# A change to a kernel

A Trainium2 kernel in raw Bass. Each change is traced through the code before it is run; then its result is given, and at the end why.

## The inputs

From the reference program:

~~~python
D_MODEL = 1024
BATCH = 1
SEQ = 256
DEPTH = 2
HEAD_DIM = 64
ROPE_THETA = 10000.0
NORM_EPS = 1e-6
N_MIXERS = 2
N_MOD = 6
A_Q_HEADS = D_MODEL // HEAD_DIM
A_KV_HEADS = A_Q_HEADS // 4
A_RADIUS = 128
B_GROUPS = ((128, 1), (512, 4), (2048, 16))
B_HEADS = D_MODEL // (2 * HEAD_DIM)
N_EXPERTS = 16
N_EXPERT_GROUPS = 4
TOP_K = 2
D_EXPERT = D_MODEL // 2
N_A_LAYERS = (DEPTH + 1) // 2
N_B_LAYERS = DEPTH // 2
kernel_name = 'hybrid_window_dilated_moe_encoder'
_drawn_inputs = setup_inputs
def setup_inputs(seed: int = 0) -> dict:
    key = jax.random.key(seed)
    ks = jax.random.split(key, 18)
    def nrm(k, shape, scale):
        return jax.random.normal(k, shape, jnp.float32) * scale
    x = nrm(ks[0], (BATCH, SEQ, D_MODEL), 1.0)
    c = nrm(ks[1], (BATCH, D_MODEL), 1.0)
    positions = jnp.arange(SEQ, dtype=jnp.int32)[None, :] + jax.random.randint(ks[2], (BATCH, 1), 0, 4096, dtype=jnp.int32)
    ada_w = nrm(ks[3], (DEPTH, D_MODEL, N_MOD * D_MODEL), 0.5 * D_MODEL ** -0.5)
    ada_b = nrm(ks[4], (DEPTH, N_MOD * D_MODEL), 0.02)
    norm_mix_g = 1.0 + nrm(ks[5], (DEPTH, D_MODEL), 0.05)
    norm_ffn_g = 1.0 + nrm(ks[6], (DEPTH, D_MODEL), 0.05)
    a_w_qkv = nrm(ks[7], (N_A_LAYERS, D_MODEL, (A_Q_HEADS + 2 * A_KV_HEADS) * HEAD_DIM), D_MODEL ** -0.5)
    a_w_o = nrm(ks[8], (N_A_LAYERS, A_Q_HEADS * HEAD_DIM, D_MODEL), (A_Q_HEADS * HEAD_DIM) ** -0.5)
    a_sink = nrm(ks[9], (N_A_LAYERS, A_Q_HEADS), 1.0)
    b_w_qkv = nrm(ks[10], (N_B_LAYERS, D_MODEL, len(B_GROUPS) * 3 * B_HEADS * HEAD_DIM), D_MODEL ** -0.5)
    b_w_o = nrm(ks[11], (N_B_LAYERS, B_HEADS * HEAD_DIM, D_MODEL), (B_HEADS * HEAD_DIM) ** -0.5)
    router_w = nrm(ks[12], (D_MODEL, N_EXPERTS), D_MODEL ** -0.5)
    router_bias = nrm(ks[13], (N_EXPERTS,), 0.01)
    exp_w_gate = nrm(ks[14], (DEPTH, N_EXPERTS, D_MODEL, D_EXPERT), D_MODEL ** -0.5)
    exp_w_up = nrm(ks[15], (DEPTH, N_EXPERTS, D_MODEL, D_EXPERT), D_MODEL ** -0.5)
    exp_w_down = nrm(ks[16], (DEPTH, N_EXPERTS, D_EXPERT, D_MODEL), D_EXPERT ** -0.5)
    final_norm_g = 1.0 + nrm(ks[17], (D_MODEL,), 0.05)
    return {'x': x, 'c': c, 'positions': positions, 'ada_w': ada_w, 'ada_b': ada_b,
            'norm_mix_g': norm_mix_g, 'norm_ffn_g': norm_ffn_g,
            'a_w_qkv': a_w_qkv, 'a_w_o': a_w_o, 'a_sink': a_sink,
            'b_w_qkv': b_w_qkv, 'b_w_o': b_w_o,
            'router_w': router_w, 'router_bias': router_bias,
            'exp_w_gate': exp_w_gate, 'exp_w_up': exp_w_up, 'exp_w_down': exp_w_down,
            'final_norm_g': final_norm_g}
def setup_inputs(seed=0):
    import zlib
    import numpy as np
    out = dict(_drawn_inputs(seed))
    spreads = {}
    factors = {'a_sink': 8.0}
    for name, (base, spread) in spreads.items():
        noise = np.random.default_rng([zlib.crc32(name.encode()), seed]).standard_normal(out[name].shape)
        drawn = base * np.exp(spread * noise) if base else spread * noise
        out[name] = __import__('jax').numpy.asarray(drawn.astype(out[name].dtype))
    for name, factor in factors.items():
        out[name] = (out[name] * factor).astype(out[name].dtype)
    return out
~~~

## The kernel

This version passes the check below. Parts that the changes do not touch are left out, as marked.

~~~python
from contextlib import ExitStack
import numpy as np
import concourse.bass as bass
from concourse import mybir
ALU = mybir.AluOpType
ACT = mybir.ActivationFunctionType
F32 = mybir.dt.float32
I32 = mybir.dt.int32
AX_X = mybir.AxisListType.X
P = 128
S, D = 256, 1024
NT = S // P
KD = D // P
HD = 64
HALF = HD // 2
A_HEADS, A_KV = 16, 4
B_HEADS, B_GRPS = 8, 3
E, GRP = 16, 4
# ... lines 19 to 23 left out
X_BLOCKS = S * TOP_K // C - 1
# ... lines 25 to 27 left out
SCALE = float(HD) ** -0.5
# ... lines 29 to 34 left out
IDENT, ONES, TRI, IOTA, INVF = 0, P, 2 * P, 3 * P, 3 * P + S
N_CONST = INVF + HALF
def token_of_row():
    t = np.arange(S).reshape(S // 16, 4, 4)
    return t.transpose(2, 1, 0).reshape(S)
def constants():
# ... lines 41 to 44 left out
    c[:, IOTA:IOTA + S] = np.arange(S)
    c[:, INVF:] = (10000.0 ** (-np.arange(0, HD, 2) / HD)).astype(np.float32)
# ... lines 47 to 51 left out
    full = np.stack([gap[:P], gap[P:]], 1)
    parts = [full <= 128, full <= 64, (own % 4 == 0) & (own <= 64 * 4), (own % 16 == 0) & (own <= 64 * 16)]
    m = np.concatenate([p.reshape(P, -1) for p in parts], 1)
    return np.where(m, 0.0, -1e30).astype(np.float32)
# ... lines 56 to 62 stand in the diff
    order += [("qkv", 1, 0)]
    for j in range(4):
        order += [("qkv", 1, 1 + j), ("ada", 1, 1, j)]
    order += [("qkv", 1, 5), ("qkv", 1, 6), ("ada", 1, 2, 0), ("ada", 1, 2, 1)]
    order += [("qkv", 1, 7), ("ada", 1, 2, 2), ("ada", 1, 2, 3), ("qkv", 1, 8), ("wo", 1, 0)]
    order += [("moe", 1, j) for j in range(3 * E)]
    return order
# ... lines 70 to 76 stand in the diff
def plan_heads():
    return [(0, 0, h, False) for h in range(A_HEADS)] + \
           [(1, g, h, g > 0) for g in range(B_GRPS) for h in range(B_HEADS)]
HEADS = plan_heads()
RUNS = {(0, 0): (range(0, 6), range(0, 16)),
# ... lines 82 to 90 stand in the diff
GATHERS = PAIRS + 1
def ropes_before(u):
    return sum(k != "v" for _, _, _, k in UNITS[:u])
def v_copies_before(u):
    return sum("v" in k for _, _, _, k in UNITS[:u])
class Own:
    def __init__(self, eng, sem):
        self.eng, self.sem, self.n, self.turn = eng, sem, 0, 0
    def __call__(self, ins):
        self.n += 1
        ins.then_inc(self.sem, 1)
        self.eng.wait_ge(self.sem, self.turn + self.n)
def build(nc, x, c, positions, ada_w, ada_b, norm_mix_g, norm_ffn_g, a_w_qkv, a_w_o, a_sink, b_w_qkv,
          b_w_o, router_w, router_bias, exp_w_gate, exp_w_up, exp_w_down, final_norm_g, const, mask, out):
    ctx = ExitStack()
    with ctx:
# ... lines 107 to 114 left out
        hT = sb("hT", [P, KD, S])
# ... lines 116 to 118 left out
        cos2 = sb("cos2", [P, NT, HD])
        sin2 = sb("sin2", [P, NT, HD])
# ... lines 121 to 130 left out
        pwT = sb("pwT", [P, S])
        x_part = sb("x_part", [P, KD * C])
        x_xg = x_part[:, :].rearrange("p (k s) -> p k s", s=C)
        x_pwT = sb("x_pwT", [P, S])
# ... lines 135 to 143 left out
        sink = sb("sink", [P, A_HEADS])
# ... lines 145 to 153 left out
        ps = ctx.enter_context(nc.psum_tensor("ps", [P, 8, 512], F32))
        ident = cst[:, IDENT:IDENT + P]
        ones = cst[:, ONES:ONES + P]
        tri = cst[:, TRI:TRI + P]
        def area(at, n):
            return shared[:, at:at + n]
        qT_all = area(0, 2048).rearrange("p (c t) -> p c t", t=S)
        kT_0 = area(2048, 1024).rearrange("p (c t) -> p c t", t=S)
        vv_0 = area(3072, 1024).rearrange("p (t n) -> p t n", t=NT)
        kT_1 = yxg[:, 0:1024].rearrange("p (c t) -> p c t", t=S)
        vv_1 = yxg[:, 1024:2048].rearrange("p (t n) -> p t n", t=NT)
        def qkv_of(layer, group):
            if layer == 0:
                return qT_all, kT_0, vv_0
            return qT_all[:, 4 * (group % 2):4 * (group % 2) + 4, :], (kT_0, kT_1)[group % 2], (vv_0, vv_1)[group % 2]
        pT = [area(6144 + 512 * b, 512) for b in range(2)]
        o_all = area(7168, 3072)
        msk = area(10240, N_MASK)
        STEPS = B_GRPS * B_HEADS
        nm = area(11776, STEPS * NT).rearrange("p (s t) -> p s t", t=NT)
        den = area(11824, STEPS * NT).rearrange("p (s t) -> p s t", t=NT)
        esk = area(11872, A_HEADS * NT).rearrange("p (s t) -> p s t", t=NT)
        mx = area(11904, NT)
        aw = area(11906, 3 * STEPS * NT).rearrange("p (j s t) -> p j s t", j=3, t=NT)
        rt = area(0, 320).rearrange("p (j n) -> p j n", j=10)
        rr = area(320, 128).rearrange("p (j n) -> p j n", j=4)
        xb = area(448, 144).rearrange("p (j n) -> p j n", j=6)
        xcmp = area(592, 2 * X_BLOCKS * E).rearrange("p (j n) -> p j n", j=2)
        xsum = area(816, 4 * X_BLOCKS).rearrange("p (j n) -> p j n", j=4)
        slot_raw = area(848, NT * E).rearrange("p (t e) -> p t e", e=E)
        rw_gain = x_part[:, 0:KD * E].rearrange("p (k e) -> p k e", e=E)
        rw_shift = x_part[:, KD * E:2 * KD * E].rearrange("p (k e) -> p k e", e=E)
        shift_sum = x_part[:, 2 * KD * E:2 * KD * E + E]
        shift_row = x_part[:, 2 * KD * E + E:2 * KD * E + 2 * E]
        oA = o_all[:, 0:2048].rearrange("p (t n) -> p t n", t=NT)
# ... lines 189 to 204 stand in the diff
        junk = area(4096, 2048).rearrange("p (t n) -> p t n", t=NT)
        xT = hT
        x_gate, x_up, x_down = (area(SLOT * j, SLOT) for j in range(3))
        ang, turns, raw, k1, k2 = (area(7168 + 64 * j, 64) for j in range(5))
        ct = area(7488, 2 * KD).rearrange("p (j k) -> p j k", j=2)
# ... lines 210 to 221 left out
        projected, rope_read, roped = sem("projected"), sem("rope_read"), sem("roped")
        v_copied, qk_turned, qk_copied = sem("v_copied"), sem("qk_turned"), sem("qk_copied")
        scored, masked, negmax, exped = sem("scored"), sem("masked"), sem("negmax"), sem("exped")
        sink_exped, p_turned, pT_copied = sem("sink_exped"), sem("p_turned"), sem("pT_copied")
        pv_done, o_copied = sem("pv_done"), sem("o_copied")
# ... lines 227 to 246 left out
            eng.wait_ge(landed[n % RING], 16 * (n // RING + 1))
        def last_use(name):
            kind, layer = name[0], name[1]
# ... lines 250 to 256 stand in the diff
            return (gate_done, up_done, down_done)[part], pairs * (1, 1, 2)[part]
        def source(name):
            kind, layer = name[0], name[1]
# ... lines 260 to 263 left out
            if kind == "qkv":
# ... lines 265 to 278 left out
        def rows_of(dram, q):
            return dram.rearrange("(a b c) d -> c b a d", a=S // 16, b=4, c=4)[q]
        def extra_block_count(eng, layer):
# ... lines 282 to 288 stand in the diff
            def load(name):
                n = LOAD[name]
                if n >= RING:
                    sp.wait_ge(*last_use(ORDER[n - RING]))
                t = slot_of(name)
                width = {"ada": 2048, "qkv": 512, "wo": D}[name[0]]
                sp.dma_start(as_chunks(t, width), source(name)).then_inc(landed[n % RING], 16)
# ... lines 296 to 316 left out
            for n in range(LOAD[("moe", 0, 0)]):
                load(ORDER[n])
                if ORDER[n] == ("qkv", 0, 1):
                    sp.dma_start(msk, mask).then_inc(s_mask, 16)
            load_experts(0)
            for n in range(LOAD[("qkv", 1, 0)], LOAD[("moe", 1, 0)]):
# ... lines 323 to 330 left out
        def _(act):
            act.wait_ge(s_c, 16)
            act.activation(ct[:, 0], cc[:, :], ACT.Exp, scale=-1.0).then_inc(c_exp, 1)
            pos_rows = positions.rearrange("o (a b c) -> c b a o", a=S // 16, b=4, c=4)
# ... lines 335 to 349 left out
            def rotary_tables():
                act.wait_ge(angles, 2)
                for t in range(NT):
                    cols = slice(t * HALF, (t + 1) * HALF)
                    act.activation(cos2[:, t, 0:HALF], ang[:, cols], ACT.Sin).then_inc(tables, 1)
                    act.activation(cos2[:, t, HALF:HD], ang[:, cols], ACT.Sin).then_inc(tables, 1)
                    act.activation(sin2[:, t, HALF:HD], turns[:, cols], ACT.Sin).then_inc(tables, 1)
# ... lines 357 to 370 left out
            def modulate(layer):
                act.wait_ge(mod_read, PIECES[layer, 0] + 1)
                for b in (1, 3):
                    act.wait_ge(xn_turned, 4 * layer + b + 1)
                    for k in (2 * b, 2 * b + 1):
                        act.activation(hT[:, k, :], ps[:, b, (k % 2) * S:(k % 2 + 1) * S], ACT.Identity,
                                       bias=colm[:, layer, 1, k:k + 1], scale=colm[:, layer, 0, k:k + 1])\
                           .then_inc(hT_act, 1)
            def norm_before_ffn(layer):
                n = 2 * layer + 1
                fetch_sqrt()
                for t in range(NT):
                    act.wait_ge(x_updated, 2 * n + t - 1)
                    act.activation(junk[:, t], xs[:, t], ACT.Square, accum_out=ss[:, t:t + 1]).then_inc(squared, 1)
                    if t == 0:
                        for b in range(2):
                            act.wait_ge(x_turned, 4 * layer + b + 1)
                            act.activation(xT[:, 4 * b:4 * b + 4, 0:P], ps[:, b, :].rearrange("p (k t) -> p k t", t=P),
                                           ACT.Copy).then_inc(xT_act, 1)
                act.wait_ge(var_ready, n + 1)
                act.activation(std[:, :], ss[:, :], ACT.Sqrt).then_inc(std_ready, 1)
            def copy_v(u):
                layer, chunk, t, kind = UNITS[u]
                vv = qkv_of(layer, chunk // 3)[2]
                act.wait_ge(projected, u + 1)
                if kind == "kv":
                    act.wait_ge(rope_read, ropes_before(u) + 1)
                    src, dst = ps[:, 6 + u % 2, 256:512], vv[:, t, 0:256]
                else:
                    src, dst = ps[:, 6 + u % 2, :], vv[:, t, :]
                act.activation(dst, src, ACT.Copy).then_inc(v_copied, 1)
            def copy_qk(u):
                layer, chunk, t, kind = UNITS[u]
                qT, kT, _ = qkv_of(layer, chunk // 3)
                r = ropes_before(u)
                act.wait_ge(qk_turned, r + 1)
                if kind == "q":
                    first = 4 * chunk if layer == 0 else 0
# ... lines 409 to 415 stand in the diff
                if u % 6 and UNITS[u - 1][3] != "v":
                    copy_qk(u - 1)
                if u % 6 == 5 and UNITS[u][3] != "v":
                    copy_qk(u)
            def copy_pT(s):
                narrow = HEADS[s][3]
                act.wait_ge(p_turned, s + 1)
# ... lines 423 to 429 stand in the diff
            def heads(steps, between, side):
                for s in steps:
                    layer, group, h, narrow = HEADS[s]
                    width = P if narrow else S
                    col = group * B_HEADS + h
                    if s - steps[0] in side:
                        side[s - steps[0]]()
# ... lines 437 to 445 stand in the diff
                           .then_inc(exped, 1)
                    if layer == 0:
                        act.activation(esk[:, h, :], nm[:, col, :], ACT.Exp, bias=sink[:, h:h + 1])\
                           .then_inc(sink_exped, 1)
                    if s - steps[0] in between:
                        unit(between[s - steps[0]])
                copy_pT(steps[-2])
                copy_pT(steps[-1])
            def copy_oT(layer):
                for b in (range(4) if layer == 0 else range(2)):
                    if b % 2:
                        act.wait_ge(o_turned, (0, 4)[layer] + b + 1)
                        act.activation(oT[:, 2 * b:2 * b + 2, :], ps[:, b, :].rearrange("p (c t) -> p c t", t=S),
                                       ACT.Copy).then_inc(oT_act, 1)
            def experts(layer):
# ... lines 461 to 464 left out
                def pair(i, first):
# ... lines 466 to 468 left out
                    act.activation(aT[:, :, :].rearrange("p f s -> p (f s)"), ps[:, 2, :], ACT.Copy).then_inc(aT_ready, 1)
                    if not first:
                        act.wait_ge(scattered, i * 4 + 4 * q0)
                    for h in range(2):
                        act.wait_ge(down_done, i * 2 + (2 * q0 + h + 1))
                        act.activation(ye[:, 512 * h:512 * h + 512], ps[:, 4 + h, :], ACT.Copy).then_inc(y_copied, 1)
# ... lines 475 to 481 left out
            def extra_block():
# ... lines 483 to 485 left out
                act.activation(aT[:, :, 0:C], ps[:, 2, 0:KF * C].rearrange("p (f s) -> p f s", s=C), ACT.Copy)\
                   .then_inc(e_aT, 1)
                act.wait_ge(e_down, blocks)
                act.activation(x_ye[0:C, :], ps[0:C, 4, :], ACT.Copy)
                act.activation(x_ye[C:P, :], ps[C:P, 5, :], ACT.Copy).then_inc(e_y, 1)
                act.reg_add(blocks, blocks, 1)
# ... lines 492 to 500 stand in the diff
            norm(2)
            gate_bias(1, 2)
            modulate(1)
            for u in RUNS[1, 0][0]:
                unit(u)
            for g in range(B_GRPS):
                heads(RUNS[1, g][1], units_between(g), {4: lambda: next_gate_bias(1)} if g == 1 else {})
# ... lines 508 to 518 left out
            act.activation(yacc[:, 1], yacc[:, 1], ACT.Copy, scale=rstd[:, 1:2]).then_inc(out_act, 1)
        @block.gpsimd
        def _(pool):
            blocks = pool.alloc_register("pool_blocks")
            pool.reg_mov(blocks, 1)
            for layer in range(2):
# ... lines 525 to 531 left out
                with pool.Fori(0, X_BLOCKS) as b:
                    with pool.If(blocks_here > b):
# ... lines 534 to 536 left out
                        for part, dst in enumerate((x_gate, x_up, x_down)):
                            pool.dma_start(as_chunks(dst, D if part == 2 else F), expert_source(layer, e, part))\
                                .then_inc(e_landed, 16)
        @block.vector
        def _(dve):
# ... lines 542 to 544 left out
            def sign(ins, s, value):
                ins.then_inc(s, 1)
                dve.wait_ge(s, value)
# ... lines 548 to 550 left out
            sign(dve.tensor_tensor(sc[:, :], cc[:, :], ct[:, 0], ALU.mult), c_silu, 1)
            def rotary_angles():
# ... lines 553 to 557 left out
                for dst, lead in ((ang, 0.25), (turns, 0.0)):
# ... lines 559 to 561 left out
                    own(dve.scalar_tensor_tensor(dst, k1, -TWO_PI_HI, raw, ALU.mult, ALU.add))
                    own(dve.scalar_tensor_tensor(k2, k1, -TWO_PI_MID, dst, ALU.mult, ALU.add))
                    own(dve.scalar_tensor_tensor(dst, k1, -TWO_PI_LO, k2, ALU.mult, ALU.add))
                    own(dve.tensor_scalar(k2, dst, lead * 2 * np.pi, PI_SAFE, ALU.add, ALU.min))
                    dve.tensor_scalar(dst, k2, -PI_SAFE, None, ALU.max).then_inc(angles, 1)
# ... lines 567 to 582 left out
            def mod(layer, part):
                n = PIECES[layer, part]
                dve.wait_ge(mod_out, n + 1)
                if n == 0:
                    dve.wait_ge(s_misc, 144)
                b = ps[:, mod_bank(layer, part, 0), :]
                if part == 0:
                    own(dve.tensor_tensor(colt[:, :], b[:, KD:2 * KD], colb[:, layer, 1], ALU.add))
                    dve.tensor_tensor(colm[:, layer, 1], b[:, 0:KD], colb[:, layer, 0], ALU.add)
                    sign(dve.scalar_tensor_tensor(colm[:, layer, 0], colt[:, :], 1.0, colg[:, layer, 0], ALU.add,
                                                  ALU.mult), mod_read, n + 1)
                elif part == 1:
                    sign(dve.tensor_tensor(colm[:, layer, 3], b[:, 0:KD], colb[:, layer, 3], ALU.add), mod_read, n + 1)
                else:
                    own(dve.tensor_tensor(colt[:, :], b[:, 0:KD], colb[:, layer, 4], ALU.add))
                    sign(dve.scalar_tensor_tensor(colm[:, layer, 2], colt[:, :], 1.0, colg[:, layer, 1], ALU.add,
                                                  ALU.mult), mod_read, n + 1)
            def gate(layer, part, halves=(0, 1)):
                n = PIECES[layer, part]
                dve.wait_ge(s_bias, 16 * (2 * layer + part))
                for h in halves:
                    dve.wait_ge(mod_out, n + 2 + h)
                    sign(dve.tensor_tensor(gate_b[:, 512 * h:512 * h + 512], ps[:, mod_bank(layer, part, 1 + h), :],
                                           bias_b[:, 512 * h:512 * h + 512], ALU.add), mod_read, n + 2 + h)
            def norm(n):
                dve.wait_ge(squared, 2 * n + 2)
                sign(dve.tensor_scalar(ss[:, :], ss[:, :], 1.0 / D, EPS, ALU.mult, ALU.add), var_ready, n + 1)
# ... lines 610 to 616 left out
            def modulate(layer):
                for b in (0, 2):
                    dve.wait_ge(xn_turned, 4 * layer + b + 1)
                    for k in (2 * b, 2 * b + 1):
                        dve.tensor_scalar(hT[:, k, :], ps[:, b, (k % 2) * S:(k % 2 + 1) * S],
                                          colm[:, layer, 0, k:k + 1], colm[:, layer, 1, k:k + 1],
                                          ALU.mult, ALU.add).then_inc(hT_dve, 1)
            def project(units, side):
                for u in units:
                    rope(u)
                    for job in side.get(u - units[0], ()):
                        job()
            def rope(u):
                layer, chunk, t, kind = UNITS[u]
# ... lines 631 to 635 left out
                n = 256 if kind == "kv" else 512
                hn = n // HD
                b = ps[:, 6 + u % 2, 0:n]
                b3 = b.rearrange("p (h d) -> p h d", d=HD)
                r2 = rope2[:, 0:n].rearrange("p (h d) -> p h d", d=HD)
                dve.wait_ge(projected, u + 1)
                own(dve.tensor_tensor(rope1[:, 0:n].rearrange("p (h d) -> p h d", d=HD), b3,
                                      cos2[:, t].unsqueeze(1).to_broadcast([P, hn, HD]), ALU.mult))
                own(dve.tensor_tensor(r2[:, :, 0:HALF], b3[:, :, HALF:HD],
                                      sin2[:, t, 0:HALF].unsqueeze(1).to_broadcast([P, hn, HALF]), ALU.mult))
                sign(dve.tensor_tensor(r2[:, :, HALF:HD], b3[:, :, 0:HALF],
                                       sin2[:, t, HALF:HD].unsqueeze(1).to_broadcast([P, hn, HALF]), ALU.mult),
# ... lines 648 to 650 left out
                if kind == "kv":
                    dup = roped_sb[r % 2].rearrange("p (j two d) -> p j two d", two=2, d=HD)
                    a, bb = (z[:, 0:n].rearrange("p (j d) -> p j d", d=HD) for z in (rope1, rope2))
                    own(dve.tensor_tensor(dup[:, :, 0], a, bb, ALU.add))
                    sign(dve.tensor_tensor(dup[:, :, 1], a, bb, ALU.add), roped, r + 1)
                else:
                    sign(dve.tensor_tensor(roped_sb[r % 2], rope1, rope2, ALU.add), roped, r + 1)
            def take_o(s):
# ... lines 659 to 665 stand in the diff
                    own(dve.reciprocal(esk[:, h], den[:, h]))
                    dve.tensor_tensor(oA[:, :, HD * h:HD * h + HD], src,
                                      esk[:, h].unsqueeze(2).to_broadcast([P, NT, HD]), ALU.mult).then_inc(o_copied, 1)
# ... lines 669 to 675 stand in the diff
                    col = group * B_HEADS + h
# ... lines 677 to 699 stand in the diff
                dve.tensor_tensor(rw_gain, rw[:, :, :], colm[:, layer, 2].unsqueeze(2).to_broadcast([P, KD, E]), ALU.mult)
                own(dve.tensor_tensor(rw_shift, rw[:, :, :], colm[:, layer, 3].unsqueeze(2).to_broadcast([P, KD, E]),
                                      ALU.mult))
                dve.reduce_sum(shift_sum, rw_shift.rearrange("p k e -> p e k"), AX_X).then_inc(shift_summed, 1)
                for b in (range(4) if layer == 0 else range(2)):
                    if b % 2 == 0:
                        dve.wait_ge(o_turned, (0, 4)[layer] + b + 1)
                        dve.tensor_copy(oT[:, 2 * b:2 * b + 2, :], ps[:, b, :].rearrange("p (c t) -> p c t", t=S))\
                           .then_inc(oT_dve, 1)
                for job in side:
                    job()
                for n in range(4):
# ... lines 712 to 717 left out
                    if h == 1:
                        sign(ins, x_updated, 4 * layer + t + 1)
            def ranks(values, n):
                for j in range(4):
                    cmp = rr[:, j, 0:4 * n].rearrange("p (g i) -> p g i", i=4)
                    one = values[:, :, j:j + 1]
                    if j < 3:
                        dve.tensor_tensor(cmp[:, :, j + 1:4], one.to_broadcast([P, n, 3 - j]), values[:, :, j + 1:4],
                                          ALU.is_ge)
                    ins = dve.tensor_tensor(cmp[:, :, 0:j + 1], one.to_broadcast([P, n, j + 1]), values[:, :, 0:j + 1],
# ... lines 728 to 731 left out
            def route(layer):
# ... lines 733 to 759 left out
                sign(dve.scalar_tensor_tensor(s3, rr[:, 0, :].rearrange("p (g i) -> p g i", i=4), 1.5,
# ... lines 761 to 767 left out
                gate(layer, 2)
                if layer == 0:
                    mod(1, 0)
# ... lines 771 to 774 left out
            def list_extra_blocks(layer):
# ... lines 776 to 787 left out
                past, before = (xcmp[:, j].rearrange("p (b e) -> p b e", e=E) for j in range(2))
# ... lines 789 to 825 left out
            def experts(layer):
# ... lines 827 to 832 left out
                def pair(i, first):
# ... lines 834 to 844 left out
                    dve.tensor_copy(pwT[:, :], ps[:, 3, 0:S]).then_inc(pwT_ready, 1)
# ... lines 846 to 849 left out
                with dve.Fori(1, PAIRS) as i:
                    own.turn = (i - 1) * per
# ... lines 852 to 855 left out
                own.turn = 0
                own.n = static + per * (PAIRS - 1)
            blocks = dve.alloc_register("dve_blocks")
            steps = dve.alloc_register("dve_steps")
            dve.reg_mov(blocks, 1)
            dve.reg_mov(steps, 0)
            def extra_block(layer, b):
                def link(ins):
                    ins.then_inc(e_dve, 1)
                    dve.reg_add(steps, steps, 1)
                    dve.wait_ge(e_dve, steps)
                e = dve.value_load(blk[0:1, layer, bass.ds(b, 1)], min_val=0, max_val=E - 1)
                start = dve.value_load(blk[0:1, layer, bass.ds(b + X_BLOCKS, 1)], min_val=C, max_val=S - C)
# ... lines 869 to 878 left out
                dve.tensor_copy(x_pwT[:, :], ps[:, 3, 0:S]).then_inc(e_xg, 1)
# ... lines 880 to 891 left out
            def ffn_out(layer):
# ... lines 893 to 897 left out
                for n in range(4):
# ... lines 899 to 906 left out
                    else:
                        sign(ins, x_updated, 4 * layer + t + 3)
            def ffn(layer):
                n = 2 * layer + 1
                for b in range(2):
                    dve.wait_ge(x_turned, 4 * layer + b + 3)
                    dve.tensor_copy(xT[:, 4 * b:4 * b + 4, P:S], ps[:, 2 + b, :].rearrange("p (k t) -> p k t", t=P))\
# ... lines 914 to 919 left out
            def ada_jobs(layer, part, *ks):
                return [lambda k=k: ada(layer, part, k) for k in ks]
# ... lines 922 to 925 left out
            rotary_angles()
            for k in range(2, KD):
                ada(0, 0, k)
# ... lines 929 to 939 stand in the diff
            normalize().then_inc(xn_ready, 1)
            modulate(1)
            project(RUNS[1, 0][0], {n + 2: ada_jobs(1, 1, n) for n in range(4)})
            jobs = {step: ada_jobs(1, 1, 4 + n) for n, step in enumerate((1, 3, 4, 5))}
            jobs[7] = [lambda: mod(1, 1), lambda: gate(1, 1, (0,))]
            heads(RUNS[1, 0][1], units_between(0), jobs)
            gate(1, 1, (1,))
            heads(RUNS[1, 1][1], units_between(1), {n: ada_jobs(1, 2, n) for n in range(KD)})
            heads(RUNS[1, 2][1], {}, {})
# ... lines 949 to 953 left out
            for g in range(B_GRPS):
# ... lines 955 to 957 left out
            sign(ins, merge_in, 1)
# ... lines 959 to 963 left out
            for g in range(B_GRPS):
                own(dve.tensor_tensor(grp(aw[:, 2], g), grp(aw[:, 0], g), z, ALU.mult))
            dve.wait_ge(o_copied, len(HEADS))
            for g in range(B_GRPS):
                for t in range(NT):
                    o = oB[:, g, t].rearrange("p (h d) -> p h d", d=HD)
                    own(dve.tensor_tensor(o, o, grp(aw[:, 2], g)[:, :, t:t + 1].to_broadcast([P, B_HEADS, HD]), ALU.mult))
# ... lines 971 to 979 left out
            sign(dve.tensor_scalar(ss[:, :], ss[:, :], 1.0 / D, EPS, ALU.mult, ALU.add), var_ready, 5)
            dve.wait_ge(std_ready, 5)
            sign(dve.reciprocal(rstd[:, :], std[:, :]), rstd_ready, 1)
# ... lines 983 to 985 left out
        def _(pe):
            def mod(layer, part, piece):
                n = PIECES[layer, part]
                sums = acc_b if (layer, part) == (1, 0) else acc[:, :]
                b = ps[:, mod_bank(layer, part, piece), :]
                if piece == 0:
                    pe.wait_ge(ada_read, 12 * layer + 4 * part + 4)
                if n + piece >= 1 and (layer, part) != (1, 0) and (part, piece) != (2, 2):
                    pe.wait_ge(mod_read, n + piece)
                if piece == 0:
                    at = {0: 0, 1: D, 2: 0}[part]
                    for j in range(2 if part == 0 else 1):
                        v = sums[:, at + D * j:at + D * j + D].rearrange("p (n k) -> p n k", k=KD)
                        for k in range(KD):
                            ins = pe.matmul(b[:, KD * j + k:KD * j + k + 1], v[:, :, k], ones[:, 0:1], start=True, stop=True)
                else:
                    at = {1: 0, 2: D}[part] + 512 * (piece - 1)
                    ins = pe.matmul(b, ones, sums[:, at:at + 512], start=True, stop=True)
                ins.then_inc(mod_out, 1)
            def turn_xn(n):
                for b in range(4):
                    if b == 0:
                        pe.wait_ge(xn_ready, n + 1)
                    for k in (2 * b, 2 * b + 1):
                        for t in range(NT):
                            ins = pe.transpose(ps[:, b, (k % 2) * S + t * P:(k % 2) * S + (t + 1) * P], xn[:, t, k, :], ident)
                    ins.then_inc(xn_turned, 1)
            def turn_x(layer, t):
                pe.wait_ge(x_updated, 4 * layer + t + 1)
                x3 = xs[:, t].rearrange("p (n k) -> p n k", k=KD)
                for k in range(KD):
                    ins = pe.transpose(ps[:, 2 * t + k // 4, (k % 4) * P:(k % 4 + 1) * P], x3[:, :, k], ident)
# ... lines 1018 to 1022 left out
                                    stop=k == KD - 1)
                return ins
            def turn(u):
                if UNITS[u][3] == "v":
# ... lines 1027 to 1039 stand in the diff
                name = ("qkv", layer, chunk)
                if t == 0:
                    arrived(pe, name)
                if u >= 2:
                    pe.wait_ge(rope_read, ropes_before(u - 1))
                    if v_copies_before(u - 1):
                        pe.wait_ge(v_copied, v_copies_before(u - 1))
                w = as_chunks(slot_of(name), 512)
                for k in range(KD):
                    ins = pe.matmul(ps[:, 6 + u % 2, :], hT[:, k, t * P:(t + 1) * P], w[:, k, :], start=k == 0,
                                    stop=k == KD - 1)
                ins.then_inc(projected, 1)
                if u % 6:
                    turn(u - 1)
                if u % 6 == 5:
                    turn(u)
            def score(s):
                layer, group, h, narrow = HEADS[s]
                qT, kT, _ = qkv_of(layer, group)
# ... lines 1059 to 1095 stand in the diff
                        for kt in range(NT):
                            ins = pe.matmul(o, pT[s % 2][:, kt * S + t * P:kt * S + (t + 1) * P], vv[:, kt, vc:vc + HD],
                                            start=kt == 0, stop=kt == NT - 1)
                ins.then_inc(pv_done, 1)
            def heads(steps, between, side):
                for s in steps:
                    score(s)
                    if s >= steps[0] + 2:
                        turn_p(s - 2)
                    if s >= steps[0] + 3:
                        p_times_v(s - 3)
                    if s - steps[0] in between:
                        unit(between[s - steps[0]])
                    if s - steps[0] in side:
                        side[s - steps[0]]()
                turn_p(steps[-2])
                p_times_v(steps[-3])
                turn_p(steps[-1])
                p_times_v(steps[-2])
                p_times_v(steps[-1])
            def mix_out(layer):
                n_ch = (8, 4)[layer]
                mod(layer, 2, 0)
                o = oA if layer == 0 else oB[:, 0]
                if layer == 0:
                    pe.wait_ge(o_copied, A_HEADS)
                else:
                    pe.wait_ge(o_ready, 1)
                for b in range(n_ch // 2):
                    for ch in (2 * b, 2 * b + 1):
                        for t in range(NT):
                            ins = pe.transpose(ps[:, b, (ch % 2) * S + t * P:(ch % 2) * S + (t + 1) * P],
                                               o[:, t, P * ch:P * ch + P], ident)
# ... lines 1129 to 1144 left out
            def route(layer):
# ... lines 1146 to 1152 left out
                mod(layer, 2, 1)
                mod(layer, 2, 2)
                if layer == 0:
                    mod(1, 0, 0)
# ... lines 1157 to 1177 left out
            def experts(layer):
# ... lines 1179 to 1191 left out
                def pair(i, first):
# ... lines 1193 to 1210 left out
                    for f in range(KF):
                        ins = pe.transpose(ps[:, 2, f * P:(f + 1) * P], sg[:, f * P:(f + 1) * P], ident)
                    ins.then_inc(a_turned, 1)
                    pe.wait_ge(pw_ready, i + (q0 + 1))
                    for t in range(NT):
                        ins = pe.transpose(ps[:, 3, t * P:(t + 1) * P], pw[:, t, :], ident)
# ... lines 1217 to 1232 left out
            def extra_block():
# ... lines 1234 to 1236 left out
                for t in range(NT):
                    ins = pe.transpose(ps[:, 3, t * P:(t + 1) * P], pw[:, t, :], ident)
# ... lines 1239 to 1244 left out
                for f in range(KF):
                    ins = pe.transpose(ps[:, 2, f * C:(f + 1) * C], sg[0:C, f * P:(f + 1) * P], ident[0:C, 0:C])
# ... lines 1247 to 1253 left out
                    rows = slice(C * h, C * h + C)
                    ins = pe.matmul(ps[:, (6, 7, 0, 1)[n], :], x_pwT[rows, t * P:(t + 1) * P], x_ye[rows, :],
                                    start=True, stop=True)
# ... lines 1257 to 1273 stand in the diff
            turn_xn(1)
            pe.wait_ge(hT_dve, 8)
            pe.wait_ge(hT_act, 8)
            for u in RUNS[1, 0][0]:
                unit(u)
            def first_sums():
                pe.wait_ge(qk_copied, ropes_before(RUNS[1, 1][0][-1] + 1))
                mod(1, 1, 0)
            heads(RUNS[1, 0][1], units_between(0), {6: first_sums, 7: lambda: mod(1, 1, 1)})
            mod(1, 1, 2)
            heads(RUNS[1, 1][1], units_between(1), {})
            heads(RUNS[1, 2][1], {}, {})
# ... lines 1286 to 1290 left out
def kernel(**inputs):
# ... lines 1292 to 1297 left out
    args = [nc.dram_tensor(name, a.shape, mybir.dt.from_np(a.dtype), kind="ExternalInput").ap()
            for name, a in arrays.items()]
    args.append(nc.dram_tensor("out", (1, S, D), F32, kind="ExternalOutput").ap())
# ... lines 1301 to 1303 left out
~~~

## The check

Each version is built for the chip and then run in the instruction-level simulator with its race detector on. The run must end, and the outputs must be finite and agree with the reference within bounds. A version can fail by a data race, a semaphore race, a deadlock, NaN or inf, wrong values, a read of memory that it has not written, or a refusal by the build. The simulator fills memory that was never written with NaN and refuses most reads of bytes that still belong to an earlier tile. The race detector takes semaphore waits and drains, with what follows from them, as order. Queue order serves between TensorE's matmuls and transposes, except in the row-tile case below; on another engine it does not order a compute instruction's write after an earlier compute instruction's read, whatever the distance. It also counts as data races, when nothing orders them, two engines on one PSUM bank and 32-partition quadrant, reads included; two matmuls from different row tiles of one tiling mode into one bank and quadrant; and two Pool instructions in which different Q7 cores both read or both write the same 16 partitions, the cores being counted from each operand's start partition. A wait on an engine's compute instruction covers its earlier compute instructions. Most reads of SBUF or PSUM bytes last written under another tensor's name are refused, padding included.

## Change 1, to the kernel above

~~~diff
--- before.py
+++ after.py
@@ -56,7 +56,7 @@
 M_A, M_B0, M_B1, M_B2, N_MASK = 0, 512, 1024, 1280, 1536
 def plan_loads():
     order = [("ada", 0, 0, j) for j in range(4)]
-    order += [("qkv", 0, j) for j in range(3)]
+    order += [("qkv", 0, j) for j in (2, 0, 1)]
     order += [("ada", 0, 1, j) for j in range(4)] + [("ada", 0, 2, j) for j in range(4)]
     order += [("wo", 0, j) for j in range(2)] + [("ada", 1, 0, j) for j in range(4)]
     order += [("moe", 0, j) for j in range(3 * E)]
@@ -70,7 +70,7 @@
 ORDER = plan_loads()
 LOAD = {name: n for n, name in enumerate(ORDER)}
 def plan_units():
-    units = [(0, c, t, "kv" if c == 2 else "q") for c in range(3) for t in range(NT)]
+    units = [(0, c, t, "kv" if c == 2 else "q") for c in (2, 0, 1) for t in range(NT)]
     units += [(1, c, t, "qkv"[c % 3]) for c in range(9) for t in range(NT)]
     return units
 UNITS = plan_units()
@@ -82,9 +82,8 @@
         (1, 0): (range(6, 12), range(16, 24)),
         (1, 1): (range(12, 18), range(24, 32)),
         (1, 2): (range(18, 24), range(32, 40))}
-BETWEEN = {1: 0, 3: 1, 4: 2, 5: 3, 6: 4, 7: 5}
-def buffers(s):
-    return 3 if HEADS[s][0] == 0 else 2
+BETWEEN_0 = {1: 4, 3: 5}
+BETWEEN_1 = {1: 0, 3: 1, 4: 2, 5: 3, 6: 4, 7: 5}
 PIECES = {(layer, part): 7 * layer + (0, 1, 4)[part] for layer in range(2) for part in range(3)}
 def mod_bank(layer, part, piece):
     return {(0, 2, 1): 6, (1, 2, 1): 6, (1, 0, 0): 2, (1, 1, 0): 5, (1, 1, 1): 5, (1, 1, 2): 5}.get((layer, part, piece), 7)
@@ -189,16 +188,12 @@
         oB = o_all.rearrange("p (g t n) -> p g t n", g=B_GRPS, t=NT)
         xnf = xn[:, :, :, :].rearrange("p t k n -> p (t k n)")
         rope1, rope2 = xnf[:, 0:512], xnf[:, 512:1024]
-        sm = [area(4096, 512), area(4608, 512), rope1]
-        pr = [area(5120, 512), area(5632, 512), rope2]
-        def score_bank(s):
-            return ps[:, s % buffers(s), :]
-        def p_bank(s):
-            return ps[:, (3 if HEADS[s][0] == 0 else 2) + s % 2, :]
-        def o_bank(s):
-            return ps[:, 5 + s % 2 if HEADS[s][0] == 0 else 4, 0:NT * HD]
-        def qk_bank(u, r):
-            return ps[:, r % 2 if UNITS[u][0] == 0 else 5, :]
+        sm = [area(4096, 512), area(4608, 512)]
+        pr = [area(5120, 512), area(5632, 512)]
+        score_bank = [ps[:, 0, :], ps[:, 1, :]]
+        p_bank = [ps[:, 2, :], ps[:, 3, :]]
+        o_bank = ps[:, 4, 0:NT * HD]
+        qk_bank = ps[:, 5, :]
         roped_sb = [xnf[:, 1024 + 512 * b:1536 + 512 * b] for b in range(2)]
         oT = hT
         yacc = hT[:, :, :].rearrange("p k s -> p (k s)").rearrange("p (t n) -> p t n", t=NT)
@@ -250,7 +245,8 @@
             if kind == "ada":
                 return ada_read, 12 * layer + 4 * name[2] + name[3] + 1
             if kind == "qkv":
-                return projected, 6 * layer + 2 * name[2] + 2
+                return projected, 2 + UNITS.index((layer, name[2], 0, {2: "kv"}.get(name[2], "q") if layer == 0 else
+                                                   "qkv"[name[2] % 3]))
             if kind == "wo":
                 return mixed, 4 * layer + 4
             part, pairs = name[2] % 6 // 2, PAIRS * layer + name[2] // 6 + 1
@@ -282,7 +278,7 @@
             eng.wait_ge(counted, layer + 1)
             return eng.value_load(blk[0:1, layer, 2 * X_BLOCKS:2 * X_BLOCKS + 1], min_val=0, max_val=X_BLOCKS)
         def units_between(group):
-            return {k: RUNS[1, group + 1][0][n] for k, n in BETWEEN.items()} if group < B_GRPS - 1 else {}
+            return {k: RUNS[1, group + 1][0][n] for k, n in BETWEEN_1.items()} if group < B_GRPS - 1 else {}
         block = ctx.enter_context(nc.Block())
         @block.sync
         def _(sp):
@@ -409,7 +405,7 @@
                     dst = qT[:, first:first + 4, t * P:(t + 1) * P]
                 else:
                     dst = kT[:, :, t * P:(t + 1) * P]
-                act.activation(dst, qk_bank(u, r).rearrange("p (c t) -> p c t", t=P), ACT.Copy).then_inc(qk_copied, 1)
+                act.activation(dst, qk_bank.rearrange("p (c t) -> p c t", t=P), ACT.Copy).then_inc(qk_copied, 1)
             def unit(u):
                 if "v" in UNITS[u][3]:
                     copy_v(u)
@@ -423,7 +419,7 @@
                 if s >= 2:
                     act.wait_ge(pv_done, s - 1)
                 n = S if narrow else 2 * S
-                act.activation(pT[s % 2][:, 0:n], p_bank(s)[:, 0:n], ACT.Copy).then_inc(pT_copied, 1)
+                act.activation(pT[s % 2][:, 0:n], p_bank[s % 2][:, 0:n], ACT.Copy).then_inc(pT_copied, 1)
             def next_gate_bias(layer):
                 act.wait_ge(mod_read, PIECES[layer, 1] + 3)
                 gate_bias(layer, 5)
@@ -437,9 +433,9 @@
                     if s >= steps[0] + 2:
                         copy_pT(s - 2)
                     act.wait_ge(negmax, s + 1)
-                    m = s % buffers(s)
-                    if s >= 3:
-                        act.wait_ge(p_turned, s + 1 - buffers(s))
+                    m = s % 2
+                    if s >= 2:
+                        act.wait_ge(p_turned, s - 1)
                     for t in range(NT):
                         act.activation(pr[m][:, t * width:(t + 1) * width], sm[m][:, t * width:(t + 1) * width],
                                        ACT.Exp, bias=nm[:, col, t:t + 1], accum_out=den[:, col, t:t + 1])\
@@ -492,9 +488,9 @@
             norm(0)
             rotary_tables()
             modulate(0)
-            for u in RUNS[0, 0][0]:
+            for u in RUNS[0, 0][0][:4]:
                 unit(u)
-            heads(RUNS[0, 0][1], {}, {4: lambda: next_gate_bias(0)})
+            heads(RUNS[0, 0][1], BETWEEN_0, {9: lambda: next_gate_bias(0)})
             copy_oT(0)
             norm_before_ffn(0)
             experts(0)
@@ -659,7 +655,7 @@
                 layer, group, h, narrow = HEADS[s]
                 dve.wait_ge(exped, 2 * s + 2)
                 dve.wait_ge(pv_done, s + 1)
-                src = o_bank(s).rearrange("p (t d) -> p t d", d=HD)
+                src = o_bank.rearrange("p (t d) -> p t d", d=HD)
                 if layer == 0:
                     dve.wait_ge(sink_exped, h + 1)
                     own(dve.tensor_tensor(den[:, h], den[:, h], esk[:, h], ALU.add))
@@ -669,7 +665,6 @@
                 else:
                     dve.tensor_copy(oB[:, group, :, HD * h:HD * h + HD], src).then_inc(o_copied, 1)
             def heads(steps, between, side):
-                behind = 4 if steps[0] == 0 else 3
                 for s in steps:
                     layer, group, h, narrow = HEADS[s]
                     width = P if narrow else S
@@ -677,23 +672,23 @@
                     m = (M_A if layer == 0 else (M_B0, M_B1, M_B2)[group])
                     dve.wait_ge((s_mask, s_mask_again)[layer], 16)
                     dve.wait_ge(scored, s + 1)
-                    sm_s = sm[s % buffers(s)]
-                    if s >= 3:
-                        dve.wait_ge(exped, 2 * (s + 1 - buffers(s)))
-                    sign(dve.scalar_tensor_tensor(sm_s[:, 0:2 * width], score_bank(s)[:, 0:2 * width], SCALE,
+                    sm_s = sm[s % 2]
+                    if s >= 2:
+                        dve.wait_ge(exped, 2 * (s - 1))
+                    sign(dve.scalar_tensor_tensor(sm_s[:, 0:2 * width], score_bank[s % 2][:, 0:2 * width], SCALE,
                                                   msk[:, m:m + 2 * width], ALU.mult, ALU.add), masked, s + 1)
                     own(dve.reduce_max(mx[:, :], sm_s[:, 0:2 * width].rearrange("p (t n) -> p t n", t=NT), AX_X))
                     if layer == 0:
                         dve.tensor_scalar(nm[:, col], mx[:, :], sink[:, h:h + 1], -1.0, ALU.max, ALU.mult).then_inc(negmax, 1)
                     else:
                         dve.tensor_scalar(nm[:, col], mx[:, :], -1.0, None, ALU.mult).then_inc(negmax, 1)
-                    if s - steps[0] >= behind:
-                        take_o(s - behind)
+                    if s - steps[0] >= 3:
+                        take_o(s - 3)
                     if s - steps[0] in between:
                         rope(between[s - steps[0]])
                     for job in side.get(s - steps[0], ()):
                         job()
-                for s in steps[-behind:]:
+                for s in steps[-3:]:
                     take_o(s)
             def mix_out(layer, side=()):
                 mod(layer, 2)
@@ -929,11 +924,11 @@
             mod(0, 0)
             modulate(0)
             dve.wait_ge(tables, 8)
-            project(RUNS[0, 0][0], {2: ada_jobs(0, 1, 0, 1), 3: ada_jobs(0, 1, 2, 3), 4: ada_jobs(0, 1, 4, 5),
-                                    5: ada_jobs(0, 1, 6, 7)})
-            side = {1: [lambda: mod(0, 1), lambda: gate(0, 1)]}
-            side.update({4 + k: ada_jobs(0, 2, k) for k in range(KD)})
-            heads(RUNS[0, 0][1], {}, side)
+            project(RUNS[0, 0][0][:4], {2: ada_jobs(0, 1, 0, 1), 3: ada_jobs(0, 1, 2, 3)})
+            side = {n: ada_jobs(0, 1, 4 + n) for n in range(4)}
+            side.update({5: [lambda: mod(0, 1)], 6: [lambda: gate(0, 1, (0,))], 7: [lambda: gate(0, 1, (1,))]})
+            side.update({8 + k: ada_jobs(0, 2, k) for k in range(KD)})
+            heads(RUNS[0, 0][1], BETWEEN_0, side)
             mix_out(0, ada_jobs(1, 0, *range(KD)))
             ffn(0)
             norm(2)
@@ -1027,13 +1022,12 @@
                     return
                 r = ropes_before(u)
                 pe.wait_ge(roped, r + 1)
-                before = 2 if UNITS[u][0] == 0 else 1
                 if u == RUNS[1, 2][0][0]:
                     pe.wait_ge(mod_read, PIECES[1, 1] + 3)
-                if r >= before:
-                    pe.wait_ge(qk_copied, r + 1 - before)
+                if r:
+                    pe.wait_ge(qk_copied, r)
                 for m in range(4):
-                    ins = pe.transpose(qk_bank(u, r)[:, m * P:(m + 1) * P], roped_sb[r % 2][:, m * P:(m + 1) * P], ident)
+                    ins = pe.transpose(qk_bank[:, m * P:(m + 1) * P], roped_sb[r % 2][:, m * P:(m + 1) * P], ident)
                 ins.then_inc(qk_turned, 1)
             def unit(u):
                 layer, chunk, t, kind = UNITS[u]
@@ -1059,37 +1053,39 @@
                 rows = slice(HD * (h % 2), HD * (h % 2) + HD)
                 kc = h // 4 if layer == 0 else h // 2
                 if h == 0:
-                    last = RUNS[layer, group][0][-1]
+                    last = RUNS[layer, group][0][3 if layer == 0 else 5]
                     pe.wait_ge(qk_copied, ropes_before(last + 1))
                     pe.wait_ge(v_copied, v_copies_before(last + 1))
-                if s >= 3:
-                    pe.wait_ge(masked, s + 1 - buffers(s))
+                if (layer, h) == (0, A_HEADS // 2):
+                    pe.wait_ge(qk_copied, 6)
+                if s >= 2:
+                    pe.wait_ge(masked, s - 1)
                 for t in range(NT):
                     q = qT[rows, h // 2, t * P:(t + 1) * P]
                     keys = kT[rows, kc, t * P:(t + 1) * P] if narrow else kT[rows, kc, :]
                     n = P if narrow else S
-                    ins = pe.matmul(score_bank(s)[:, t * n:(t + 1) * n], q, keys, start=True, stop=True)
+                    ins = pe.matmul(score_bank[s % 2][:, t * n:(t + 1) * n], q, keys, start=True, stop=True)
                 ins.then_inc(scored, 1)
             def turn_p(s):
                 narrow = HEADS[s][3]
                 pe.wait_ge(exped, 2 * s + 2)
                 if s >= 2:
                     pe.wait_ge(pT_copied, s - 1)
-                probs = pr[s % buffers(s)]
+                probs = pr[s % 2]
                 for t in range(NT):
                     for kt in range(1 if narrow else NT):
                         src = probs[:, t * P:(t + 1) * P] if narrow else probs[:, t * S + kt * P:t * S + (kt + 1) * P]
-                        ins = pe.transpose(p_bank(s)[:, kt * S + t * P:kt * S + (t + 1) * P], src, ident)
+                        ins = pe.transpose(p_bank[s % 2][:, kt * S + t * P:kt * S + (t + 1) * P], src, ident)
                 ins.then_inc(p_turned, 1)
             def p_times_v(s):
                 layer, group, h, narrow = HEADS[s]
                 vv = qkv_of(layer, group)[2]
                 vc = HD * (h // 4 if layer == 0 else h)
                 pe.wait_ge(pT_copied, s + 1)
-                if s >= 2:
-                    pe.wait_ge(o_copied, s - 1 if layer == 0 else s)
+                if s:
+                    pe.wait_ge(o_copied, s)
                 for t in range(NT):
-                    o = o_bank(s)[:, t * HD:(t + 1) * HD]
+                    o = o_bank[:, t * HD:(t + 1) * HD]
                     if narrow:
                         ins = pe.matmul(o, pT[s % 2][:, t * P:(t + 1) * P], vv[:, t, vc:vc + HD], start=True, stop=True)
                     else:
@@ -1257,17 +1253,14 @@
                 ins.then_inc(e_scattered, 1)
                 pe.reg_add(blocks, blocks, 1)
                 pe.wait_ge(e_added, blocks)
-            def mod_and_gate(layer, part):
-                for piece in range(3):
-                    mod(layer, part, piece)
             pe.wait_ge(s_const, 80)
             turn_xn(0)
             mod(0, 0, 0)
             pe.wait_ge(hT_dve, 4)
             pe.wait_ge(hT_act, 4)
-            for u in RUNS[0, 0][0]:
+            for u in RUNS[0, 0][0][:4]:
                 unit(u)
-            heads(RUNS[0, 0][1], {}, {1: lambda: mod_and_gate(0, 1)})
+            heads(RUNS[0, 0][1], BETWEEN_0, {5: lambda: mod(0, 1, 0), 6: lambda: mod(0, 1, 1), 7: lambda: mod(0, 1, 2)})
             mix_out(0)
             route(0)
             experts(0)
~~~

### Trace

1. The diff in order.
- `plan_loads`, `plan_units`: layer 0 chunks now run 2, 0, 1; this moves `ORDER`, `LOAD` and `UNITS[0:6]`.
- `BETWEEN_0 = {1: 4, 3: 5}` is new, `BETWEEN` becomes `BETWEEN_1`, and `buffers` goes.
- `sm` and `pr` shrink to two areas each; scores use banks 0-1, turned probabilities 2-3, output 4, turned q/k 5.
- `last_use` for qkv now derives from `UNITS.index`, on semaphore `projected`.
- ACT: `copy_qk`, `copy_pT` and the `p_turned` wait use the fixed banks; units 0-3 run before the heads, units 4 and 5 within them; the bias job moves to step 9.
- DVE: `take_o` lags 3, the `exped` wait is `2 * (s - 1)`, and the ada, mod and gate jobs are moved.
- PE: `turn` waits `qk_copied >= r`; `score` has a new `last` and an extra wait at h = 8; `p_times_v` waits `o_copied >= s`; the mod pieces go to steps 5, 6 and 7.

2. Units after the change: u=0 (0,2,0,kv), u=1 (0,2,1,kv), u=2 (0,0,0,q), u=3 (0,0,1,q), u=4 (0,1,0,q), u=5 (0,1,1,q). No layer 0 kind equals "v", so `ropes_before(u)` = u for u up to 6. `v_copies_before(2)` = 2 and `v_copies_before(4)` = 2.

3. Does `last_use` still name the right `projected` count? Chunk 2 has index 0 and gives 2, chunk 0 has index 2 and gives 4, chunk 1 has index 4 and gives 6. For layer 1 chunk c the index is 6 + 2c, giving 8 + 2c, equal to the former `6 * layer + 2 * c + 2`. Each value is reached only after both row tiles of that chunk, so the slot is free then. The mask DMA still follows ("qkv", 0, 1), now the last of the three qkv loads.

4. First units on PE. Unit 0 projects into bank 6, unit 1 into bank 7, and then `if u % 6: turn(u - 1)` runs turn(0). That waits `roped >= 1`, writes bank 5 and signs `qk_turned` 1. Unit 2 reuses bank 6: it waits `rope_read >= ropes_before(1)` = 1 and `v_copied >= v_copies_before(1)` = 1. ACT's `copy_v(0)` itself waits `rope_read >= 1` and `projected >= 1`, so DVE and ACT reads of bank 6 are ordered and both precede the rewrite. After unit 2 comes turn(1), with `qk_copied >= 1`; after unit 3 comes turn(2), with `qk_copied >= 2`.

5. Can ACT supply those copies in time? ACT unit(1) runs `copy_v(1)` and `copy_qk(0)`; unit(2) runs `copy_qk(1)`; unit(3) runs `copy_qk(2)`. `copy_qk(0)` waits `qk_turned >= 1`, already issued by PE. `copy_qk(1)` waits 2, and turn(1) asks only for copy 0. No cycle here. After unit(3) the greatest reachable values are `qk_turned` 3 and `qk_copied` 3. The `u % 6 == 5` branch, which flushes the current unit, is not entered for u = 3 on either engine.

6. What does `score(0)` demand? PE issues `for u in RUNS[0, 0][0][:4]: unit(u)` and then `heads`. The first call in the loop is `score(s)` with s = 0, h = 0. There `last = RUNS[layer, group][0][3 if layer == 0 else 5]` is range(0, 6)[3] = 3, and `pe.wait_ge(qk_copied, ropes_before(last + 1))` is `ropes_before(4)` = 4. Question: does anything issued before this wait produce copy number 4? Copy 4 is `copy_qk(3)`, which waits `qk_turned >= 4`, signed only by turn(3). PE calls turn(3) from `unit(4)`, through `if u % 6: turn(u - 1)`. `unit(4)` is at `between` step 1, after `score(0)` and `score(1)` on the same queue. So PE waits for work that lies behind its own wait.

7. Could ACT get to copy 3 some other way, or is there another increment? `qk_copied` is incremented in `copy_qk` alone among the printed lines, and in the ACT stream `copy_qk(3)` belongs to `unit(4)`, after step 1 of its heads. Before that, ACT's step 0 waits `negmax >= 1`. DVE produces it only after `dve.wait_ge(scored, s + 1)` = 1, and `scored` comes from `score(0)`. ACT, DVE and PE therefore all stand still: PE on `qk_copied >= 4` with the value at 3, DVE on `scored >= 1` with 0, ACT on `negmax >= 1` with 0. The old code escaped this because all six units ran first and unit 5 turned both 4 and 5, making the count 6 attainable.

8. Might DVE feed the missing piece? It runs `rope(3)` in `project`, so `roped` reaches 4 and the data for turn(3) is ready in `roped_sb[1]`. The PE transpose is missing, and PE is blocked. The left-out lines of `rope` (631-635, 648-650) can add waits on DVE but cannot issue a PE transpose. `turn`, `unit` and `score` up to the wait are printed, diff included.

9. Could an earlier failure overtake it? Prologue banks: `turn_xn` uses 0-3, mod(0, 0) bank 7, projections 6 and 7, turns bank 5. The PE write of bank 7 by unit 1 follows `hT_dve >= 4`, which DVE reaches only after its `mod(0, 0)` read. Bank 5 is handed back and forth by `qk_turned` and `qk_copied`. Nothing before the wait reads unwritten bytes: `hT` is complete at the two counts of 4.

10. Remaining places, briefly. Score reuse of bank s % 2 at s = 2 waits `masked >= 1`. The DVE write of `sm[0]` at s = 2 waits `exped >= 2`; the ACT write of `pr[0]` waits `p_turned >= 1`. `p_times_v(1)` waits `o_copied >= 1`, and `take_o(0)` at DVE step 3 needs only `pv_done >= 1`, which PE also issues at step 3 after `score(3)`. The h = 8 wait for 6 copies would be served by unit 5 at step 3. Those rotations are consistent but are never reached.

11. Weighing: the blocked wait at `score(0)` holds on every schedule, since it depends on program order within PE and on counts fixed by `UNITS`. It comes before any head is computed. The forecast is a deadlock, with PE waiting for a fourth q/k copy whose transpose it has yet to issue.

Verdict before the run: it deadlocks (chance of passing: 2 in 100).

### Result

The version deadlocked.

~~~text
DeadlockException: Deadlock detected!
simulate(): machine quiescent with 23 timeline(s) still parked — deadlock:
  core 0 I-1055: parked on SemWait { wait: SyncWait { sync_type: semaphore, id: 141, ant_name: Some("scored"), wait_mode: sem_ge_imm, wait_value: Some(1), wait_reg: None }, receive_overhead_ns: 7 }
  core 0 I-2868: parked on SemWait { wait: SyncWait { sync_type: semaphore, id: 140, ant_name: Some("qk_copied"), wait_mode: sem_ge_imm, wait_value: Some(4), wait_reg: None }, receive_overhead_ns: 12 }
  core 0 I-288: parked on SemWait { wait: SyncWait { sync_type: semaphore, id: 143, ant_name: Some("negmax"), wait_mode: sem_ge_imm, wait_value: Some(1), wait_reg: None }, receive_overhead_ns: 8 }
[cut]
~~~

## Trying a fix

Trace step 6 found this. The `qk_copied` wait for 4 is `score(0)` on PE; the `scored` and `negmax` waits for 1 are DVE and ACT behind it. `turn(3)` and `copy_qk(3)` must move into unit 3, since head 0 reads both row tiles; the count stays.

~~~diff
--- before.py
+++ after.py
@@ -410,7 +410,7 @@
                 if "v" in UNITS[u][3]:
                     copy_v(u)
-                if u % 6 and UNITS[u - 1][3] != "v":
+                if u % 6 and u != 4 and UNITS[u - 1][3] != "v":
                     copy_qk(u - 1)
-                if u % 6 == 5 and UNITS[u][3] != "v":
+                if (u == 3 or u % 6 == 5) and UNITS[u][3] != "v":
                     copy_qk(u)
             def copy_pT(s):
@@ -1044,7 +1044,7 @@
                                     stop=k == KD - 1)
                 ins.then_inc(projected, 1)
-                if u % 6:
+                if u % 6 and u != 4:
                     turn(u - 1)
-                if u % 6 == 5:
+                if u == 3 or u % 6 == 5:
                     turn(u)
             def score(s):
~~~

Before `score(0)`, PE issues `turn(3)` after copy 3 and ACT issues `copy_qk(3)`, so the count reaches 4. Unit 4 repeats neither, and unit 5 still brings turns and copies to 6 before head 8. At step 3 the needed scores, `pv_done` and `projected` precede the turns, so no new cycle appears. The left-out ring depth and the waits in `rope` and `ada` remain the main risk of a hidden second fault. Chance of passing: 85 in 100.

The patched version passed the check.

The run confirms that the wait in `score(0)` is now met and that units 4 and 5 bring the later counts in time; it was not run on a chip. The patch cures the fault and keeps units 4 and 5 among the heads. The two hunks were run only together. The ring depth and the left-out waits were named as risks, not used as a cause.

## Why change 1 failed

The deciding rule comes from the code: an in-order queue cannot meet a wait whose increment depends on its own later instruction. Before the change the flush at unit 5 came ahead of the first score, so no score waited for a turn issued behind it. A chip would hang too: the Trainium skill's hang page lists unsatisfiable semaphore waits as a cause. Not run on one.

The trace in hindsight. The forecast of a deadlock was right. Step 6 decided it, with the count from step 5, and both hold. Step 8, that `roped` reaches 4, leans partly on left-out lines of `rope`, and step 9's remark on unwritten bytes leans on other left-out lines; neither carries the finding. Step 10 says that `take_o(0)` needs only `pv_done >= 1`; it also waits for `exped >= 2` and `sink_exped >= 1`, which ACT supplies at its step 0, so the slip does not touch the forecast. The first result settles the doubt whether some other increment lifts the count to 4: none did. Step 10's rotations were not reached in the failing run; the patched version went through them and passed.

To carry over. When a software-pipelined loop is cut short and its last stage is flushed only at a fixed index, count the increments that can happen, on any engine, without an instruction that stands behind the first consumer's wait in its own queue, and compare the count with the value awaited.
